# A change to a kernel

A Trainium2 kernel in raw Bass. Each change is traced through the code before it is run; then its result is given, and at the end why.

## The inputs

From the reference program:

~~~python
D_MODEL = 1024
BATCH = 1
SEQ = 512
DEPTH = 2
HEAD_DIM = 64
BLOCK = 128
EPS = 1e-6
NEG = -1e30
A_HEADS = 8
A_KV_HEADS = 2
IDX_HEADS = 8
IDX_DIM = 64
TOPK_MAX = 256
LRU_WIDTH = 512
LRU_BLOCKS = 8
CONV_WIDTH = 4
LRU_C = 8.0
C_HEADS = 8
Q_LORA = 256
KV_LORA = 128
QK_NOPE = 64
QK_ROPE = 32
V_DIM = 64
ROPE_THETA = 10000.0
D_HEADS = 8
D_KV_HEADS = 2
WINDOW = 128
N_BRANCH = 4
BRANCH_WIDTH = 512
N_ALIBI = A_HEADS + D_HEADS
D_FF = 2816
IN_SPLITS = (A_HEADS * HEAD_DIM, A_KV_HEADS * HEAD_DIM, A_KV_HEADS * HEAD_DIM,
             IDX_HEADS * IDX_DIM, IDX_DIM, IDX_HEADS,
             LRU_WIDTH, LRU_WIDTH,
             Q_LORA, KV_LORA + QK_ROPE,
             D_HEADS * HEAD_DIM, D_KV_HEADS * HEAD_DIM, D_KV_HEADS * HEAD_DIM,
             N_BRANCH * D_MODEL)
IN_WIDTH = sum(IN_SPLITS)
kernel_name = "hybrid_gated_dsa_rglru_mla_swa_macaron"
gather_rows = jax.vmap(lambda rows, idx: rows[idx])
~~~

The reference program's inputs, by name, type and shape:

~~~text
x: float32 [1, 512, 1024]
c: float32 [1, 1024]
w_ada: float32 [2, 1024, 9216]
b_ada: float32 [2, 9216]
norm_g: float32 [2, 6, 1024]
ffn1_w_in: float32 [2, 1024, 5632]
ffn1_w_out: float32 [2, 2816, 1024]
w_in: float32 [2, 1024, 7656]
conv_w: float32 [2, 4, 512]
conv_b: float32 [2, 512]
lru_wa: float32 [2, 8, 64, 64]
lru_ba: float32 [2, 512]
lru_wx: float32 [2, 8, 64, 64]
lru_bx: float32 [2, 512]
lru_lambda: float32 [2, 512]
mla_g_q: float32 [2, 256]
mla_g_kv: float32 [2, 128]
mla_w_uq: float32 [2, 256, 768]
mla_w_ukv: float32 [2, 128, 1024]
swa_sinks: float32 [2, 8]
w_branch: float32 [2, 4, 512, 1024]
w_out: float32 [2, 1024, 1024]
ffn2_w_in: float32 [2, 1024, 5632]
ffn2_w_out: float32 [2, 2816, 1024]
~~~

## The kernel

This version passes the check below. Parts that the changes do not touch are left out, as marked.

~~~python
from contextlib import ExitStack
import numpy as np
import concourse.bass as bass
from concourse import mybir
F32 = mybir.dt.float32
F32R = mybir.dt.float32r
ALU = mybir.AluOpType
ACT = mybir.ActivationFunctionType
AX_X = mybir.AxisListType.X
P = 128
DEPTH, D, T, FF = 2, 1024, 512, 2816
KD = D // P
TB = T // P
FT = FF // P
HEADS, HD = 8, 64
NOPE, ROPE = 64, 32
TOPK = min(256, T // 4)
NADA = 9
EPS = 1e-6
BIG = 1e30
A_SCALE = HD ** -0.5
C_SCALE = (NOPE + ROPE) ** -0.5
SLOPES = [2.0 ** (-8.0 * i / 16) for i in range(1, 17)]
SLOPE = {"D": SLOPES[:8], "A": SLOPES[8:]}
LRU_T = 512 // P
UNROLL = 4
RING, LEAD = 4, 3
_PAR = [("b_ada", NADA * KD), ("norm_g", 6 * KD), ("conv_w", 4 * LRU_T), ("conv_b", LRU_T), ("ba", LRU_T),
# ... lines 29 to 33 left out
NPAR = _at
ADA_ORDER = [2, 3, 4, 5, 6, 7, 8, 0, 1]
SLOT_OF = {c: i for i, c in enumerate(ADA_ORDER)}
TR_LAG, PV_LAG = 3, 4
VTOK_BANK = {"D": 7, "A": 3}
Y_LAG = HEADS - 1 + PV_LAG + 1
STEPS = HEADS * TB
NS = 3 * STEPS
STEPS_ALL = NS - HEADS + Y_LAG + 1
TOPK_STEPS = NS - HEADS - 4
S_SLOTS, PT_SLOTS = 4, 3
PARTS = 4
def mixer_schedule():
    def quarters(units):
        for it in units:
            for part in range(PARTS - 1):
                yield ("part", it, part)
            yield it
    def attention(fills, topk):
# ... lines 53 to 55 left out
        for st in range(STEPS_ALL):
# ... lines 57 to 62 left out
            if PV_LAG <= st < NS + PV_LAG and (st - PV_LAG) % 2:
                yield ("pv", st)
    def merge(n):
        for mp in range(KD // 2):
            yield ("gate", n, 2 * mp)
            yield ("gate", n, 2 * mp + 1)
            yield ("branch", n, mp)
    yield from [("in", "cq", 0), ("in", "cq", 1), ("in", "ckv", 0), ("in", "misc", 0), ("cstats",), ("in", "iq", 0),
                ("cbcast",), ("in", "iq", 1), ("cnorm",), ("in", "iq", 2), ("uq", 0), ("krope",), ("in", "iq", 3),
                ("qrope", 0), ("uq", 1), ("ukv",), ("wi",)]
    fill = list(quarters([("in", "dk", 0), ("in", "dv", 0)]))
    for n in range(HEADS * (TB - 1)):
        yield ("index", n // HEADS + 1, n % HEADS)
        if n % 3 == 2:
            yield fill.pop(0)
        if n == HEADS - 1:
            yield ("qrope", 1)
    rounds = [("topk", b, r) for b in range(1, TB) for r in range(TOPK // 8)]
    first = list(quarters([("in", "dq", j) for j in range(4)] + [("in", "aq", j) for j in range(4)] +
                        [("in", "ak", 0), ("in", "av", 0)]))
    third = list(quarters([*merge("D"), *[("in", "rx", j) for j in range(LRU_T)]]))
    second = list(quarters(merge("C")))
    yield from attention([(0, STEPS + 2, [*first[:2], ("vtok", "D"), *first[2:]]),
                          (STEPS + 2, 2 * STEPS + 4, [*second[:2], ("vtok", "A"), *second[2:]]),
                          (2 * STEPS + 4, STEPS_ALL, third)], rounds)
# ... lines 88 to 108 left out
MIXER = list(mixer_schedule())
BRANCHES = ["C", "D", "A", "B"]
Y_OF = {n: i % 2 for i, n in enumerate(BRANCHES)}
ATT = ["C", "D", "A"]
HEAD_AT = {"C": range(HEADS), "D": (0, 4, 1, 5, 2, 6, 3, 7), "A": (0, 4, 1, 5, 2, 6, 3, 7)}
PARTED = {it[1] for it in MIXER if it[0] == "part"}
UNIT_KINDS = ("in", "uq", "ukv", "gate", "branch", "out")
MIX_UNITS = [it for it in MIXER if it[0] in UNIT_KINDS]
U_BANK = {it: c for c, it in enumerate(it for it in MIXER if it[0] in ("in", "gate"))}
# ... lines 118 to 123 left out
V_USES = _d
FFN_UNITS = 2 * FT + FT
U_FFN = (0, FFN_UNITS + len(MIX_UNITS))
U_MIX = FFN_UNITS
UNITS = 2 * FFN_UNITS + len(MIX_UNITS)
U_OF = {it: U_MIX + i for i, it in enumerate(MIX_UNITS)}
ADA_FFN = (5, 3)
ADA_OUT = ADA_FFN[0]
ADA_GROUPS = KD
PE_ROWS = 2
ADA_ROWS = [[[], [0], [1], [2]], [[3], [4], [5, 6], [7]]]
ADA_LOADS = [[[], [0, 1], [2], [3]], [[4], [5], [6], [7]]]
C_IN = 32
def ada_chunks(l, f):
    return ADA_FFN[f] - (2 if f == 1 and l == DEPTH - 1 else 0)
def ends(l, n):
    return l == DEPTH - 1 and n == 2
class Signal:
    def __init__(self, sem, per_layer, start=0):
        self.sem, self.per_layer, self.start = sem, per_layer, start
    def at(self, l, n):
        return l * self.per_layer + (self.start + n)
def trunk_kernel(nc, stream, ada, ada0, pars, par0, cvec, ccol, consts, mixc, lruw, x_in, out):
    with ExitStack() as ctx:
        base = 16512
        marks = {}
        def at(name, shape, dt, where):
            return nc.alloc_sbuf_tensor_at(name, shape, dt, offset=base + where)
        K = 1024
        x = at("x", [P, TB, D], F32, 0)
        hH = at("h_high", [P, KD, T], F32R, 16 * K)
        hL = at("h_low", [P, KD, T], F32R, 32 * K)
# ... lines 156 to 159 left out
        M0 = 96 * K
# ... lines 161 to 172 left out
        silu_dram = nc.dram_tensor("silu_row", (1, D), F32, kind="Internal").ap()
# ... lines 174 to 177 left out
        gain_dram = nc.dram_tensor("post_gain_row", (1, D), F32, kind="Internal").ap()
        hu_act = at("h_full_act", [P, 2, 2 * P], F32, Z0 + 4 * K)
        junk = at("squares_out", [P, 2, T], mybir.dt.bfloat16, Z0 + 6 * K)
        yg0 = at("y_gain_0", [P, TB, T], F32, X0)
        yg1 = at("y_gain_1", [P, T], F32, X0 + 8 * K)
        hu = at("h_full", [P, 2, 2 * P], F32, X0 + 10 * K)
        yH = [at(f"y_high{i}", [P, 4, T], F32R, M0 + 16 * K * i) for i in range(2)]
        yL = [at(f"y_low{i}", [P, 4, T], F32R, M0 + 16 * K * i + 8 * K) for i in range(2)]
        qN = at("q_nope", [P, HEADS // 2, T], F32, M0 + 16 * K)
        qR = at("q_rope", [P, HEADS // 4, T], F32, M0 + 24 * K)
        kR = at("k_rope", [P, T], F32, M0 + 28 * K)
        kN = at("k_nope", [P, HEADS // 2, T], F32, M0 + 40 * K)
        vC = at("v_mla", [P, TB, T], F32, X0)
        q_raw = at("q_rope_raw", [P, T], F32, M0 + 30 * K)
        q_swap = at("q_rope_swapped", [P, T], F32, M0 + 38 * K)
        latent = at("latent", [P, 3, T], F32, M0 + 32 * K)
        merged = at("merged", [P, KD, T], F32, M0 + 32 * K)
        mH = at("merged_high", [P, KD, T], F32R, M0)
        mixcs = at("mixer_consts", [P, 4 * T + 2 * P], F32, M0 + 48 * K)
        dist, causal, rope_cos, rope_sin = (mixcs[:, i * T:(i + 1) * T] for i in range(4))
        window = mixcs[:, 4 * T:4 * T + 2 * P]
        S0 = M0 + 57 * K
        sq_kv = at("squares_kv", [P, T], F32, S0)
        latent_sq = [sq[:, 0], sq[:, 1], sq_kv[:, :]]
# ... lines 202 to 207 left out
        iq = at("iq", [P, 4, T], F32, V0)
# ... lines 209 to 221 left out
        PAD = 3
# ... lines 223 to 234 left out
        def tiny(name, n):
            small[name] = at(name, [P, n], F32, C0 + marks.setdefault("at", 0))
            marks["at"] += (4 * n + 31) // 32 * 32
            return small[name]
# ... lines 239 to 251 left out
        wi = tiny("wi", TB * 8)
# ... lines 253 to 265 left out
        bank = [ctx.enter_context(nc.psum_tensor(f"bank{i}", [P, T], F32)) for i in range(8)]
        def sig(name, per_layer, start=0):
            return Signal(ctx.enter_context(nc.semaphore(name)), per_layer, start)
# ... lines 269 to 299 left out
        NB = 3
        CN = 3
# ... lines 302 to 321 left out
        hua_ready = sig("h_full_act_ready", KD * NB)
# ... lines 323 to 328 left out
        u_evicted = sig("u_evicted", len(U_BANK), 2)
        v_evicted = sig("v_evicted", V_USES, 2)
        qn_evicted = sig("q_nope_evicted", HEADS // 2)
        qr_evicted = sig("q_rope_evicted", HEADS // 4)
        uq_done = sig("uq_done", 4)
        q_raw_ready = sig("q_rope_raw_ready", 2)
        q_swapped = sig("q_rope_swapped", 2 * 16 * 8)
        k_swapped = sig("k_rope_swapped", 16 * 2)
        kv_done = sig("kv_done", 7)
        kv_evicted = sig("kv_evicted", 8)
        kr_ready = sig("k_rope_ready", 1)
        wi_psum = sig("wi_psum", 1)
        wi_ready = sig("wi_ready", 1)
        NI = HEADS * (TB - 1)
# ... lines 343 to 377 left out
        def use_of(l, u):
            return (l * UNITS + u) % RING, (l * UNITS + u) // RING
        def split_high(eng, l, u, i=0):
            slot, n = use_of(l, u)
            eng.wait_ge(raw_full[slot].sem, raw_full[slot].at(0, 16 * (n + i + 1)))
            eng.wait_ge(unit_done[slot].sem, unit_done[slot].at(0, n + i))
            eng.activation(wH[:, slot], raw[:, slot], ACT.Copy).then_inc(hi_ready[slot].sem, 1)
        def split_low(eng, l, u, i=0):
            slot, n = use_of(l, u)
            eng.wait_ge(hi_ready[slot].sem, hi_ready[slot].at(0, n + i + 1))
            eng.tensor_tensor(wL[:, slot], raw[:, slot], wH[:, slot].bitcast(F32), ALU.subtract
                              ).then_inc(lo_ready[slot].sem, 1)
        def unit_ready(eng, l, u, i=0):
            slot, n = use_of(l, u)
            eng.wait_ge(lo_ready[slot].sem, lo_ready[slot].at(0, n + i + 1))
            return slot
        def wait_unit(eng, l, u, i=0):
            slot, n = use_of(l, u)
            eng.wait_ge(unit_done[slot].sem, unit_done[slot].at(0, n + i + 1))
        def product(eng, o, slot, col, rows, rhs_h, rhs_l, first, last):
            a, b = wH[rows, slot, col:col + P], wL[rows, slot, col:col + P]
            eng.matmul(o, a, rhs_h, start=first, stop=False)
            eng.matmul(o, a, rhs_l, start=False, stop=False)
            return eng.matmul(o, b, rhs_h, start=False, stop=last)
        def token_product(eng, o, slot, kt, lhs_h, lhs_l, first, last):
            a, b = wH[:, slot, kt * T:(kt + 1) * T], wL[:, slot, kt * T:(kt + 1) * T]
            eng.matmul(o, lhs_h, a, start=first, stop=False)
            eng.matmul(o, lhs_l, a, start=False, stop=False)
            return eng.matmul(o, lhs_h, b, start=False, stop=last)
        def h_at(n):
            return 2 * KD * (n + 1) + (CN if n == 1 else 0)
        H_C = 2 * KD * 2
        def wait_y(eng, l, n, tb, u_last):
            if tb < TB - 1:
                eng.wait_ge(y_done.sem, y_done.at(l, (TB - 1) * n + tb + 1))
            else:
                wait_unit(eng, l, u_last)
        block = ctx.enter_context(nc.Block())
        @block.sync
        def _(sp):
# ... lines 418 to 431 left out
            def load_unit(l, u, i=0):
                slot, n = use_of(l, u)
                if l * UNITS + u >= DEPTH * UNITS:
                    return
                sp.wait_ge(lo_ready[slot].sem, lo_ready[slot].at(0, n + i))
                src = stream[bass.ds(l * UNITS + u + RING * i, 1)]
                sp.dma_start(raw[:, slot], src.rearrange("a p n -> p (a n)")).then_inc(raw_full[slot].sem, 16)
            def load_ada(s, src, l, n):
                sp.wait_ge(ada_used.sem, ada_used.at(l, n + s - 1))
                sp.dma_start(ada_raw[:, s % 2], src.rearrange("a b p n -> p (a b n)")).then_inc(
                    ada_full[s % 2].sem, 16)
            sp.wait_ge(silu_ready.sem, 1)
            sp.dma_start(silu_dram, silu_start[0:1, :]).then_inc(silu_saved.sem, 16)
            sp.wait_ge(silu_saved.sem, 16)
            def save_gain(l, n):
                sp.wait_ge(gain_vec.sem, gain_vec.at(l, n + 1))
                sp.dma_start(gain_dram.rearrange("a (k p) -> p (a k)", p=P), vecC[:, :],
                             allow_slow_non_contiguous=True).then_inc(gain_saved.sem, 16)
            def load_gain(l, n):
                sp.wait_ge(gain_saved.sem, gain_saved.at(l, 16 * (n + 1)))
                sp.dma_start(gain[:, :], gain_dram.partition_broadcast(P)).then_inc(gain_ready.sem, 16)
            def swap_queries(l, u):
                sp.wait_ge(q_raw_ready.sem, q_raw_ready.at(l, u + 1))
                half = ROPE // 2
                for i in range(8):
                    sp.dma_start(q_swap[half * i:half * i + half, :], q_raw[half * (i ^ 1):half * (i ^ 1) + half, :]
                                 ).then_inc(q_swapped.sem, 16)
            def load_silu(l, f):
                sp.wait_ge(ada_free.sem, ada_free.at(l, f + 1))
                sp.dma_start(silu_c[:, :], silu_dram.partition_broadcast(P)).then_inc(silu_in.sem, 16)
            def load_chunk(l, f, i, opened=0):
                c = i + (ADA_OUT + 1) * f
                for half in range(2):
                    for j in range(4):
                        if half or j >= opened:
                            load_unit(l, U_FFN[f] + j + RING, 2 * i + half)
                        for s in ADA_LOADS[half][j]:
                            load_ada(s, ada[bass.ds(l * NADA + c, 1), s:s + 1], l, 8 * c)
# ... lines 470 to 510 left out
            for i in range(2 * TB):
                tb, half = i // 2, slice(T * (i % 2), T * (i % 2) + T)
                sp.wait_ge(x_ready.sem, x_ready.at(DEPTH - 1, 2 * TB * 2 + i + 1))
                sp.dma_start(out[:, tb, half], x[:, tb, half]).then_inc(stored.sem, 16)
            sp.wait_ge(stored.sem, 16 * 2 * TB)
        def keys(g):
            br, st = ATT[g // STEPS], g % STEPS
            b, h = st // HEADS, HEAD_AT[br][st % HEADS]
            k0 = max(0, b - 1) if br == "D" else 0
            return br, b, h, k0, b + 1 - k0
        def score_bank(g):
            return bank[(4, 5, 2, 3)[g % 4] if g < STEPS else 4 + g % 2]
        def y_block(st):
            return (st - Y_LAG) // HEADS if st >= Y_LAG and (st - Y_LAG) % HEADS == 0 else None
# ... lines 525 to 529 left out
            def rstd(l, n, tb):
                c = slice(tb, tb + 1)
                pool.wait_ge(msx_ready.sem, msx_ready.at(l, TB * n + tb + 1))
                pool.tensor_tensor(rsx[:, c], msx[:, c], mhalf[:, 0:1], ALU.pow).then_inc(rsx_ready.sem, 1)
            def closing(l, n):
                for tb in range(TB):
                    c = slice(tb, tb + 1)
                    pool.wait_ge(msy_ready.sem, msy_ready.at(l, TB * n + tb + 1))
                    pool.tensor_tensor(rsy[:, c], msy[:, c], mhalf[:, 0:1], ALU.pow).then_inc(rsy_ready.sem, 1)
                    if not ends(l, n):
                        rstd(l, n, tb)
            def reciprocals(l, g):
                _, b, h, _, _ = keys(g)
                c = 8 * (b % 2) + h
                pool.wait_ge(probs_ready.sem, probs_ready.at(l, g + 1))
                pool.tensor_tensor(recip[:, g % 8:g % 8 + 1], rsum[:, c:c + 1], mone, ALU.pow
                                   ).then_inc(recip_ready.sem, 1)
# ... lines 547 to 550 left out
                    def turn(i):
                        for pp in range(2):
                            pool.wait_ge(ffn_hi.sem, ffn_hi.at(l, f * FT + 2 * i + pp + 1))
                            m = bass.ds(2 * i + pp, 1)
                            pool.tensor_tensor(fL[:, m, :], act[:, pp:pp + 1, :], fH[:, m, :].bitcast(F32),
                                               ALU.subtract).then_inc(ffn_lo.sem, 1)
# ... lines 557 to 566 left out
        def bank_of(it):
            return bank[{"ckv": 2, "misc": 3}.get(it[1], U_BANK[it] % 2)]
        def evict(s, l, it, dst, scale=1.0):
            wait_unit(s, l, U_OF[it])
            s.activation(dst, bank_of(it)[:, :], ACT.Copy, scale=scale).then_inc(u_evicted.sem, 1)
        def merged_high(s, l, m0):
            for m in (m0, m0 + 1):
                s.wait_ge(merged_ready.sem, merged_ready.at(l, m + 1))
                s.activation(mH[:, m], merged[:, m], ACT.Copy).then_inc(mhi_ready.sem, 1)
        def merged_low(v, l, m0):
            for m in (m0, m0 + 1):
                v.wait_ge(mhi_ready.sem, mhi_ready.at(l, m + 1))
                op = v.tensor_tensor(mL[:, m], merged[:, m], mH[:, m].bitcast(F32), ALU.subtract)
            op.then_inc(mlo_ready.sem, 1)
        def scalar_mixer(s, l, split_high, squares_0):
            for it in MIXER:
# ... lines 583 to 586 left out
                if kind == "in":
# ... lines 588 to 613 left out
                    elif name == "dk":
                        s.wait_ge(qr_evicted.sem, qr_evicted.at(l, HEADS // 4))
                        s.wait_ge(kr_ready.sem, kr_ready.at(l, 1))
                        evict(s, l, it, dk[:, :])
# ... lines 618 to 642 left out
                elif kind == "cnorm":
                    for j in range(CN):
                        s.wait_ge(u_ready.sem, u_ready.at(l, j + 1))
                        s.activation(yH[0][:, j], tu[:, j % 2], ACT.Copy).then_inc(hh_ready.sem, 1)
                elif kind == "uq":
                    for i in range(2):
                        s.wait_ge(uq_done.sem, uq_done.at(l, 2 * it[1] + i + 1))
                        s.activation(qN[:, 2 * it[1] + i], bank[4 + i][:, :], ACT.Copy, scale=-C_SCALE
                                     ).then_inc(qn_evicted.sem, 1)
                    wait_unit(s, l, U_OF[it])
                    if it[1] == 1:
                        s.wait_ge(qr_evicted.sem, qr_evicted.at(l, 1))
                    s.activation(q_raw[:, :], bank[6 + it[1]][:, :], ACT.Copy, scale=-C_SCALE
                                 ).then_inc(q_raw_ready.sem, 1)
                elif kind == "ukv":
                    for t in range(8):
                        if t < 7:
                            s.wait_ge(kv_done.sem, kv_done.at(l, t + 1))
                        else:
                            wait_unit(s, l, U_OF[it])
                        src = bank[4 + t % 4]
                        if t < HEADS // 2:
                            s.activation(kN[:, t], src[:, :], ACT.Copy).then_inc(kv_evicted.sem, 1)
                        else:
                            s.activation(vC[:, t - HEADS // 2], src[:, :], ACT.Copy).then_inc(kv_evicted.sem, 1)
                elif kind == "index":
                    b, h = it[1], it[2]
# ... lines 670 to 681 left out
                elif kind == "att":
# ... lines 683 to 698 left out
                    if 1 <= st < NS + 1:
# ... lines 700 to 702 left out
                        s.activation(s_sb[:, g % S_SLOTS, 0:P * nk], s_sb[:, g % S_SLOTS, 0:P * nk], ACT.Copy,
                                     scale=recip[:, g % 8:g % 8 + 1]).then_inc(norm_ready.sem, 1)
                    if st < NS:
                        g = st
# ... lines 707 to 735 left out
                elif kind == "scan":
                    j = it[1]
                    s.wait_ge(yb_ready.sem, yb_ready.at(l, j + 1))
                    s.activation(yH[Y_OF["B"]][:, j], lru_v[:, j], ACT.Copy).then_inc(yhi_ready.sem, 1)
                elif kind == "split_merged":
                    merged_high(s, l, KD - 2)
# ... lines 742 to 745 left out
        def _(s):
            def squares_0(l, n, u):
                wait_unit(s, l, u)
                for tb in range(TB):
                    if tb > 1:
                        s.drain()
                    s.activation(junk[:, tb % 2], bank[4 + tb][:, :], ACT.Square, accum_out=ssq0[:, tb:tb + 1]
                                 ).then_inc(ssq0_ready.sem, 1)
            def squares_x(tb, half):
                s.activation(junk[:, half], x[:, tb, T * half:T * half + T], ACT.Square,
                             accum_out=sx[:, TB * half + tb:TB * half + tb + 1]).then_inc(sx_ready.sem, 1)
            def x_squares(l, n, tb):
                for half in range(2):
                    s.wait_ge(x_ready.sem, x_ready.at(l, 2 * (TB * n + tb) + half + 1))
                    squares_x(tb, half)
            def x_norm(l, n, tb):
                s.wait_ge(rsx_ready.sem, rsx_ready.at(l, TB * n + tb + 1))
                s.activation(xn[:, :, tb * P:(tb + 1) * P], x[:, tb].rearrange("p (k n) -> p k n", k=KD), ACT.Copy,
                             scale=rsx[:, tb:tb + 1]).then_inc(xn_ready.sem, 1)
            def closing(l, n, u_last):
                for tb in range(TB):
                    s.drain()
                    wait_y(s, l, n, tb, u_last)
                    s.activation(junk[:, 0], bank[tb][:, :], ACT.Square, accum_out=ssq1[:, tb:tb + 1]
                                 ).then_inc(ssq1_ready.sem, 1)
                    if ends(l, n):
                        continue
                    if tb >= 1:
                        x_norm(l, n, tb - 1)
                    if tb == 2:
                        split_high(s, l, u_last + 1)
                    if tb < TB - 1:
                        x_squares(l, n, tb)
                    if tb == 2:
                        split_high(s, l, u_last + 2)
                        split_high(s, l, u_last + 3)
            def opening(l, n, u_first):
                shift = shift_col(n % NB)
                def full(pair, j):
                    s.wait_ge(tr_ready.sem, tr_ready.at(l, KD * (n + 1) + 4 * pair + j // 2 + 1))
                    if j >= 6:
                        s.wait_ge(h_ready.sem, h_ready.at(l, h_at(n) + KD * pair + j - 3))
                    s.activation(hu_act[:, j % 2], bank[4 + j // 2][:, 2 * P * (j % 2):2 * P * (j % 2 + 1)],
                                 ACT.Identity, scale=vecA[:, j:j + 1], bias=shift(j)).then_inc(hua_ready.sem, 1)
                def high(pair, j):
                    done = KD // 2 * (2 * (n + 1) + pair) + 2 * (j // 4) + j % 2 + 1
                    if j % 4 < 2:
                        s.wait_ge(hu_ready.sem, hu_ready.at(l, done))
                        src = hu[:, j % 2]
                    else:
                        s.wait_ge(hua_ready.sem, hua_ready.at(l, done))
                        src = hu_act[:, j % 2]
                    s.activation(hH[:, j, 2 * P * pair:2 * P * (pair + 1)], src, ACT.Copy).then_inc(hh_ready.sem, 1)
                high(0, 0)
                high(0, 1)
                full(0, 2)
                high(0, 2)
                full(0, 3)
                high(0, 3)
                x_squares(l, n, TB - 1)
                full(0, 6)
                high(0, 4)
                high(0, 5)
                x_norm(l, n, TB - 1)
                high(0, 6)
                full(0, 7)
                high(0, 7)
                split_high(s, l, u_first + LEAD)
                full(1, 2)
                high(1, 0)
                high(1, 1)
                full(1, 3)
                high(1, 2)
                high(1, 3)
                full(1, 6)
                high(1, 4)
                high(1, 5)
                full(1, 7)
                high(1, 6)
                high(1, 7)
            def shift_col(which):
                c = SLOT_OF[[3, 6, 0][which]]
                return lambda j: mod[:, c * KD + j:c * KD + j + 1]
            s.wait_ge(consts_in.sem, 16 * 4)
            s.activation(skt[:, KD:2 * KD], skt[:, 0:KD], ACT.Tanh, scale=0.5).then_inc(c_tanh.sem, 1)
            s.activation(silu_start[:, :], c_row[:, :], ACT.Tanh, scale=0.5).then_inc(c_tanh.sem, 1)
            for tb in range(TB):
                s.wait_ge(x_loaded[tb].sem, 16)
# ... lines 834 to 838 left out
            for tb in range(2):
                s.activation(x_start[:, tb], x[:, tb], ACT.Copy, scale=rsx[:, tb:tb + 1]).then_inc(start_xn[0].sem, 1)
            split_high(s, 0, 0)
            for j in range(KD):
# ... lines 843 to 848 left out
                s.wait_ge(start_hu.sem, j + 1)
                s.activation(hH[:, j], tu[:, j % 2], ACT.Copy).then_inc(start_hh.sem, 1)
                if j == 0:
                    for u in range(1, LEAD):
                        split_high(s, 0, u)
            split_high(s, 0, LEAD)
            for l in range(DEPTH):
                if l > 0:
                    opening(l, -1, U_FFN[0])
                for f in range(2):
# ... lines 859 to 875 left out
                    if f == 0:
                        s.wait_ge(sp_in.sem, sp_in.at(l, 1))
                        s.activation(lt[1][:, :], lt[0][:, :], ACT.Exp, scale=-1.0).then_inc(sp_exp.sem, 1)
                    n = 2 * f
                    for q in range(FT - LEAD):
# ... lines 881 to 889 left out
        def pars_load(v, l):
            v.tensor_copy(parv[:, 0:NPAR], all_par[:, bass.ds(l, 1), :].rearrange("p a n -> p (a n)"))
            v.drain()
# ... lines 893 to 921 left out
        def vector_mixer(v, l, diagonal, normalise, gain_build, gains_0):
            kept = None
            for it in MIXER:
# ... lines 925 to 942 left out
                elif kind == "cbcast":
# ... lines 944 to 946 left out
                    diagonal(diag2[:, 1], TB).then_inc(diag2_ready.sem, 1)
                elif kind == "cnorm":
                    v.wait_ge(bc_ready.sem, bc_ready.at(l, 1))
                    normalise(l)
                elif kind == "qrope":
                    u = it[1]
                    v.wait_ge(q_raw_ready.sem, q_raw_ready.at(l, u + 1))
                    v.tensor_tensor(qR[:, u], q_raw[:, :], rope_cos, ALU.mult)
                    v.wait_ge(q_swapped.sem, q_swapped.at(l, 16 * 8 * (u + 1)))
                    v.tensor_tensor(q_swap[:, :], q_swap[:, :], rope_sin, ALU.mult)
                    v.drain()
                    v.tensor_tensor(qR[:, u], qR[:, u], q_swap[:, :], ALU.add).then_inc(qr_evicted.sem, 1)
                    v.drain()
                elif kind == "krope":
                    v.drain()
                    v.wait_ge(mixc_in.sem, mixc_in.at(l, 16))
                    v.wait_ge(u_evicted.sem, u_evicted.at(l, U_BANK[("in", "misc", 0)] + 1))
                    v.tensor_tensor(kR[64:96, :], misc[64:96, :], rope_cos[64:96, :], ALU.mult)
                    v.wait_ge(k_swapped.sem, k_swapped.at(l, 16 * 2))
                    v.tensor_tensor(k_swap[64:96, :], k_swap[64:96, :], rope_sin[64:96, :], ALU.mult)
# ... lines 967 to 1110 left out
        def y_low(v, l, st):
            blk = y_block(st)
            if blk is not None:
                v.wait_ge(yhi_ready.sem, yhi_ready.at(l, blk + 1))
                cols = slice(blk % TB * P, (blk % TB + 1) * P)
                i = Y_OF[ATT[blk // TB]]
                v.tensor_tensor(yL[i][:, :, cols], bank[7][:, :].rearrange("p (t n) -> p t n", t=4),
                                yH[i][:, :, cols].bitcast(F32), ALU.subtract).then_inc(ylo_ready.sem, 1)
        @block.vector
        def _(v):
            def diagonal(dst, col):
                return v.tensor_tensor(dst, ident[:, None, :].broadcast_to([P, TB, P]),
                                       rs[:, col:col + TB][:, :, None].broadcast_to([P, TB, P]), ALU.mult)
            def normalise(l):
                g = PAR["g_q"]
                def low(j):
                    v.wait_ge(hh_ready.sem, hh_ready.at(l, H_C + j + 1))
                    v.tensor_tensor(yL[0][:, j], tu[:, j % 2], yH[0][:, j].bitcast(F32), ALU.subtract
                                    ).then_inc(h_ready.sem, 1)
# ... lines 1130 to 1138 left out
            def shift_col(which):
                c = SLOT_OF[[3, 6, 0][which]]
                return lambda j: mod[:, c * KD + j:c * KD + j + 1]
            def pre_vector(which):
                c = SLOT_OF[[4, 7, 1][which]] * KD
                g = PAR["norm_g"] + [2, 4, 0][which] * KD
                v.scalar_tensor_tensor(vecA[:, :], mod[:, c:c + KD], 1.0, parv[:, g:g + KD], ALU.add, ALU.mult)
            def vectors(l, which):
                c = SLOT_OF[[2, 5, 8][which]] * KD
                g = PAR["norm_g"] + [1, 3, 5][which] * KD
                v.scalar_tensor_tensor(vecC[:, :], mod[:, c:c + KD], [0.5, 1.0, 0.5][which], parv[:, g:g + KD],
                                       ALU.mult, ALU.mult).then_inc(gain_vec.sem, 1)
                if not ends(l, which):
                    pre_vector(which)
            def gain_build(l, n):
                v.drain()
                if n != 1:
                    v.wait_ge(ffn_lo.sem, ffn_lo.at(l, (n // 2 + 1) * FT))
                vectors(l, n)
                v.drain()
            def gains_0(l, n):
                v.wait_ge(gain_ready.sem, gain_ready.at(l, 16 * (n + 1)))
                for tb in range(TB):
                    v.wait_ge(ssq0_ready.sem, ssq0_ready.at(l, TB * n + tb + 1))
                    v.tensor_tensor(yg0[:, tb], bank[4 + tb][:, :], gain[:, 0:T], ALU.mult)
                v.tensor_scalar(ssq0e, ssq0, 1.0 / D, 4 * EPS, ALU.mult, ALU.add)
                v.drain()
            def mean_x(l, n, tb):
                c = slice(tb, tb + 1)
                v.wait_ge(sx_ready.sem, sx_ready.at(l, 2 * (TB * n + tb) + 2))
                v.tensor_scalar(sxe[:, c], sx[:, c], 1.0 / D, EPS, ALU.mult, ALU.add)
                v.drain()
                v.scalar_tensor_tensor(msx[:, c], sx[:, TB + tb:TB + tb + 1], 1.0 / D, sxe[:, c], ALU.mult, ALU.add
                                       ).then_inc(msx_ready.sem, 1)
            def mean_y(l, n, tb):
                c = slice(tb, tb + 1)
                v.wait_ge(ssq1_ready.sem, ssq1_ready.at(l, TB * n + tb + 1))
                v.scalar_tensor_tensor(msy[:, c], ssq1[:, c], 1.0 / D, ssq0e[:, c], ALU.mult, ALU.add
                                       ).then_inc(msy_ready.sem, 1)
            def scaled_y(tb):
                v.tensor_tensor(yg1[:, :], bank[tb][:, :], gain[:, T:D], ALU.mult)
            def update_x(l, n, tb):
                c = slice(tb, tb + 1)
                v.wait_ge(rsy_ready.sem, rsy_ready.at(l, TB * n + tb + 1))
                for half, y in ((0, yg0[:, tb]), (1, yg1[:, :])):
                    xt = x[:, tb, T * half:T * half + T]
                    v.scalar_tensor_tensor(xt, y, rsy[:, c], xt, ALU.mult, ALU.add).then_inc(x_ready.sem, 1)
# ... lines 1186 to 1200 left out
                v.drain()
            def opening(l, n, u_first):
                shift = shift_col(n % NB)
                def low(pair, j):
                    cols = slice(2 * P * pair, 2 * P * (pair + 1))
                    v.wait_ge(hh_ready.sem, hh_ready.at(l, h_at(n) + KD * pair + j + 1))
                    v.tensor_tensor(hL[:, j, cols], (hu if j % 4 < 2 else hu_act)[:, j % 2],
                                    hH[:, j, cols].bitcast(F32), ALU.subtract).then_inc(h_ready.sem, 1)
                def full(pair, j):
                    if j % 2 == 0:
                        v.wait_ge(tr_ready.sem, tr_ready.at(l, KD * (n + 1) + 4 * pair + j // 2 + 1))
                    v.tensor_scalar(hu[:, j % 2], bank[4 + j // 2][:, 2 * P * (j % 2):2 * P * (j % 2 + 1)],
                                    vecA[:, j:j + 1], shift(j), ALU.mult, ALU.add).then_inc(hu_ready.sem, 1)
                mean_y(l, n, TB - 1)
                full(0, 0)
                full(0, 1)
                scaled_y(TB - 1)
                low(0, 0)
                low(0, 1)
                v.drain()
                update_x(l, n, TB - 1)
                v.drain()
                full(0, 4)
                low(0, 2)
                full(0, 5)
                low(0, 3)
                mean_x(l, n, TB - 1)
                for j in range(4, KD):
                    low(0, j)
                split_low(v, l, u_first + LEAD)
                v.drain()
                full(1, 0)
                full(1, 1)
                low(1, 0)
                low(1, 1)
                v.drain()
                full(1, 4)
                low(1, 2)
                full(1, 5)
                for j in range(3, KD):
                    low(1, j)
                v.drain()
            def ada_step(s):
                row = ada_raw[:, s % 2]
                v.tensor_tensor_reduce(row, row, silu_c[:, :], 1.0, 0.0, ALU.mult, ALU.add,
                                       mod_sum[:, s:s + 1]).then_inc(ada_used.sem, 1)
            for slot in range(RING):
                v.sem_inc(lo_ready[slot].sem, 1)
# ... lines 1249 to 1271 left out
            def start_low(j):
                v.wait_ge(start_hh.sem, j + 1)
                v.tensor_tensor(hL[:, j], tu[:, j % 2], hH[:, j].bitcast(F32), ALU.subtract).then_inc(start_h.sem, 1)
            for j in range(KD):
                v.wait_ge(ada_start_in[j].sem, 16)
# ... lines 1277 to 1309 left out
            for l in range(DEPTH):
# ... lines 1311 to 1315 left out
                for f in range(2):
                    u0 = U_FFN[f]
                    c0 = (ADA_OUT + 1) * f
                    def add_bias(c):
                        v.drain()
                        v.tensor_tensor(mod[:, bass.ds(c * KD, KD)], mod_sum[:, :],
                                        parv[:, bass.ds(PAR["b_ada"] + c * KD, KD)], ALU.add)
                        v.drain()
                    def turn(i, half=0, c=None, first=False):
                        def steps(group):
                            if c is not None:
                                for s in ADA_ROWS[half][group]:
                                    if s == 0:
                                        v.wait_ge(silu_in.sem, silu_in.at(l, 16 * (f + 1)))
                                    full = ada_full[s % 2]
                                    v.wait_ge(full.sem, full.at(l, 16 * (4 * c + s // 2 + 1)))
                                    ada_step(s)
                        for pp in range(2):
# ... lines 1334 to 1386 left out
            def step(q, kt, tb):
                a, j = q // half, q % half
                k = 2 * j + kt
                cols = slice(tb * P, (tb + 1) * P)
                return token_product(pe, bank[4 - 4 * a + tb][:, :], use_of(l, u0 + q)[0], kt, lhs_h[:, k, cols],
                                     lhs_l[:, k, cols], k == 0, k == units - 1)
# ... lines 1393 to 1414 left out
            def h_block(tb):
                pe.wait_ge(xn_ready.sem, xn_ready.at(l, TB * n + tb + 1))
                for j in range(KD):
                    at = 2 * P * (j % 2) + P * (tb % 2)
                    mm = pe.transpose(bank[4 + j // 2][:, at:at + P], xn[:, j, tb * P:(tb + 1) * P], ident[:, :])
                    if tb % 2 and j % 2:
                        mm.then_inc(tr_ready.sem, 1)
            def products(pair, k):
                cols = slice(2 * P * pair, 2 * P * (pair + 1))
                pe.wait_ge(h_ready.sem, h_ready.at(l, h_at(n) + KD * pair + k + 1))
                for j, slot in enumerate(slots):
                    mm = product(pe, bank[j][:, cols], slot, k * P, slice(0, P), hH[:, k, cols], hL[:, k, cols], k == 0,
                                 k == KD - 1)
                    if pair == 1 and k == KD - 1:
                        mm.then_inc(unit_done[slot].sem, 1)
# ... lines 1430 to 1443 left out
            def fill(count, b=0):
                for _ in range(count):
                    pe.matmul(bank[b][:, :], ident[:, :], c_row[:, 0:T], start=True, stop=True)
            def scale_row(j):
                pe.wait_ge(ada_start_in[j].sem, 16)
                if j >= 1:
                    pe.wait_ge(start_vec.sem, j)
                for k in range(KD):
                    mm = pe.matmul(bank[3][:, j:j + 1], ada_start[:, 2 * j + 1, k * P:(k + 1) * P], recip[:, k:k + 1],
                                   start=k == 0, stop=k == KD - 1)
                mm.then_inc(start_scale.sem, 1)
            def x_tile(j):
                if j >= 4:
                    pe.wait_ge(start_hu.sem, j - 3)
                for tb in range(TB):
                    mm = pe.transpose(bank[4 + j % 4][:, tb * P:(tb + 1) * P], x_start[:, tb, j * P:(j + 1) * P],
                                      ident[:, :])
                mm.then_inc(start_tr.sem, 1)
# ... lines 1462 to 1484 left out
        def tensor_mixer(pe, l):
            opening(pe, l, 0, [U_OF[it] for it in MIXER[:LEAD]])
            for it in MIXER[LEAD:]:
# ... lines 1488 to 1556 left out
                elif kind == "index":
                    b, h = it[1], it[2]
                    n = HEADS * (b - 1) + h
                    if n == 0:
                        pe.wait_ge(u_evicted.sem, u_evicted.at(l, U_BANK[("in", "iq", 3)] + 1))
                        pe.wait_ge(kv_evicted.sem, kv_evicted.at(l, 6))
                    if n == 2:
# ... lines 1564 to 1619 left out
                    def k_ready(k):
                        if k % 2 == 0:
                            pe.wait_ge(mlo_ready.sem, mlo_ready.at(l, k // 2 + 1))
                    def banks_1():
                        pe.wait_ge(v_evicted.sem, v_evicted.at(l, V_USES))
                        pe.wait_ge(u_evicted.sem, u_evicted.at(l, len(U_BANK)))
# ... lines 1626 to 1628 left out
        def tensor_attention(pe, l, st):
            if st < NS:
                g = st
                br, b, h, k0, nk = keys(g)
                if g == 0:
                    pe.wait_ge(relu_ready.sem, relu_ready.at(l, NI))
                    pe.wait_ge(kr_ready.sem, kr_ready.at(l, 1))
                    pe.wait_ge(qr_evicted.sem, qr_evicted.at(l, 2))
                elif g == STEPS:
                    pe.wait_ge(u_evicted.sem, u_evicted.at(l, U_BANK[("in", "dq", 3)] + 1))
# ... lines 1639 to 1697 left out
                    def turn(i, units=range(4)):
                        for j in units:
                            if j % 2 == 0:
                                pe.wait_ge(pair_done.sem, pair_done.at(l, f * FT + 2 * i + j // 2 - 1))
                            slot = unit_ready(pe, l, u0 + j, i)
                            for k in range(KD):
                                mm = product(pe, bank[j][:, :], slot, k * P, slice(0, P), hH[:, k], hL[:, k], k == 0,
                                             k == KD - 1)
                            mm.then_inc(unit_done[slot].sem, 1)
# ... lines 1707 to 1712 left out
                    def k_ready(k):
                        pe.wait_ge(ffn_lo.sem, ffn_lo.at(l, f * FT + k + 1))
                    def banks_1():
                        pe.wait_ge(pair_done.sem, pair_done.at(l, f * FT + FT))
# ... lines 1717 to 1719 left out
def _units(w_ffn_in, w_ffn_out):
    gu = w_ffn_in.reshape(KD, P, 2, FT, P).transpose(3, 2, 1, 0, 4).reshape(2 * FT, P, KD * P)
    wo = w_ffn_out.reshape(FT // 2, 2, P, 2, D // 2).transpose(3, 0, 2, 1, 4).reshape(FT, P, KD * P)
    return [gu, wo]
def _tile(w, cols):
    return w[:, cols].reshape(-1, P, len(cols)).transpose(1, 0, 2).reshape(1, P, -1)
def _mixer_units(w_in, w_uq, w_ukv, w_branch, w_out):
    splits = {}
    at = 0
# ... lines 1729 to 1735 left out
    def cols(name, j):
        s = splits
        if name == "misc":
            kr = s["c_kv"] + P
            return np.r_[s["i_k"] + r(64), kr + r(ROPE), np.tile(s["i_w"] + r(8), 4)]
        if name in ("aq", "dq"):
            return pairs(s[name[0] + "_q"], j)
        o = s[{"cq": "c_q", "ckv": "c_kv", "iq": "i_q", "ak": "a_k", "av": "a_v", "dk": "d_k", "dv": "d_v",
               "rx": "r_x", "rg": "r_g"}[name]]
        return o + P * j + r(P)
    branch_at = {n: i for i, n in enumerate("ABCD")}
    out = []
    for it in MIX_UNITS:
# ... lines 1749 to 1770 left out
def _feature_major(a):
    return np.ascontiguousarray(a).reshape(-1, P).T
def _constants():
# ... lines 1774 to 1779 left out
    half = ROPE // 2
# ... lines 1781 to 1783 left out
    rope_cos = np.tile(np.concatenate([cos, cos]), (4, 1))
    rope_sin = np.tile(np.concatenate([-sin, sin]), (4, 1))
    mixc = np.concatenate([dist, causal, rope_cos, rope_sin, window], axis=1)
    return np.concatenate([np.eye(P), np.ones((P, P))], axis=1).astype(np.float32), mixc.astype(np.float32)
def kernel(**inputs):
# ... lines 1789 to 1829 left out
    args = [nc.dram_tensor(k, v.shape, F32, kind="ExternalInput").ap() for k, v in arrays.items()]
    args.append(nc.dram_tensor("out", (P, TB, D), F32, kind="ExternalOutput").ap())
# ... lines 1832 to 1836 left out
~~~

## The check

Each version is built for the chip and then run in the instruction-level simulator with its race detector on. The run must end, and the outputs must be finite and agree with the reference within bounds. A version can fail by a data race, a semaphore race, a deadlock, NaN or inf, wrong values, a read of memory that it has not written, or a refusal by the build. The simulator fills memory that was never written with NaN and refuses most reads of bytes that still belong to an earlier tile. The race detector takes semaphore waits and drains, with what follows from them, as order. Queue order serves between TensorE's matmuls and transposes, except in the row-tile case below; on another engine it does not order a compute instruction's write after an earlier compute instruction's read, whatever the distance. It also counts as data races, when nothing orders them, two engines on one PSUM bank and 32-partition quadrant, reads included; two matmuls from different row tiles of one tiling mode into one bank and quadrant; and two Pool instructions in which different Q7 cores both read or both write the same 16 partitions, the cores being counted from each operand's start partition. A wait on an engine's compute instruction covers its earlier compute instructions. Most reads of SBUF or PSUM bytes last written under another tensor's name are refused, padding included.

## Change 1, to the kernel above

~~~diff
--- before.py
+++ after.py
@@ -68,15 +68,13 @@
             yield ("gate", n, 2 * mp + 1)
             yield ("branch", n, mp)
     yield from [("in", "cq", 0), ("in", "cq", 1), ("in", "ckv", 0), ("in", "misc", 0), ("cstats",), ("in", "iq", 0),
-                ("cbcast",), ("in", "iq", 1), ("cnorm",), ("in", "iq", 2), ("uq", 0), ("krope",), ("in", "iq", 3),
-                ("qrope", 0), ("uq", 1), ("ukv",), ("wi",)]
+                ("cbcast",), ("in", "iq", 1), ("cnorm",), ("in", "iq", 2), ("uq", 0), ("uq", 1), ("krope",), ("in", "iq", 3),
+                ("qrope", 0), ("ukv",), ("qrope", 1), ("wi",)]
     fill = list(quarters([("in", "dk", 0), ("in", "dv", 0)]))
     for n in range(HEADS * (TB - 1)):
         yield ("index", n // HEADS + 1, n % HEADS)
         if n % 3 == 2:
             yield fill.pop(0)
-        if n == HEADS - 1:
-            yield ("qrope", 1)
     rounds = [("topk", b, r) for b in range(1, TB) for r in range(TOPK // 8)]
     first = list(quarters([("in", "dq", j) for j in range(4)] + [("in", "aq", j) for j in range(4)] +
                         [("in", "ak", 0), ("in", "av", 0)]))
@@ -188,8 +186,8 @@
         kR = at("k_rope", [P, T], F32, M0 + 28 * K)
         kN = at("k_nope", [P, HEADS // 2, T], F32, M0 + 40 * K)
         vC = at("v_mla", [P, TB, T], F32, X0)
-        q_raw = at("q_rope_raw", [P, T], F32, M0 + 30 * K)
-        q_swap = at("q_rope_swapped", [P, T], F32, M0 + 38 * K)
+        q_raw = [at(f"q_rope_raw{i}", [P, T], F32, M0 + w * K) for i, w in enumerate((30, 32))]
+        q_swap = [at(f"q_rope_swapped{i}", [P, T], F32, M0 + w * K) for i, w in enumerate((38, 34))]
         latent = at("latent", [P, 3, T], F32, M0 + 32 * K)
         merged = at("merged", [P, KD, T], F32, M0 + 32 * K)
         mH = at("merged_high", [P, KD, T], F32R, M0)
@@ -454,7 +452,7 @@
                 sp.wait_ge(q_raw_ready.sem, q_raw_ready.at(l, u + 1))
                 half = ROPE // 2
                 for i in range(8):
-                    sp.dma_start(q_swap[half * i:half * i + half, :], q_raw[half * (i ^ 1):half * (i ^ 1) + half, :]
+                    sp.dma_start(q_swap[u][half * i:half * i + half, :], q_raw[u][half * (i ^ 1):half * (i ^ 1) + half, :]
                                  ).then_inc(q_swapped.sem, 16)
             def load_silu(l, f):
                 sp.wait_ge(ada_free.sem, ada_free.at(l, f + 1))
@@ -650,9 +648,7 @@
                         s.activation(qN[:, 2 * it[1] + i], bank[4 + i][:, :], ACT.Copy, scale=-C_SCALE
                                      ).then_inc(qn_evicted.sem, 1)
                     wait_unit(s, l, U_OF[it])
-                    if it[1] == 1:
-                        s.wait_ge(qr_evicted.sem, qr_evicted.at(l, 1))
-                    s.activation(q_raw[:, :], bank[6 + it[1]][:, :], ACT.Copy, scale=-C_SCALE
+                    s.activation(q_raw[it[1]][:, :], bank[6 + it[1]][:, :], ACT.Copy, scale=-C_SCALE
                                  ).then_inc(q_raw_ready.sem, 1)
                 elif kind == "ukv":
                     for t in range(8):
@@ -770,7 +766,7 @@
                                  ).then_inc(ssq1_ready.sem, 1)
                     if ends(l, n):
                         continue
-                    if tb >= 1:
+                    if tb in (1, 2):
                         x_norm(l, n, tb - 1)
                     if tb == 2:
                         split_high(s, l, u_last + 1)
@@ -783,46 +779,42 @@
                 shift = shift_col(n % NB)
                 def full(pair, j):
                     s.wait_ge(tr_ready.sem, tr_ready.at(l, KD * (n + 1) + 4 * pair + j // 2 + 1))
-                    if j >= 6:
+                    if j >= 4:
                         s.wait_ge(h_ready.sem, h_ready.at(l, h_at(n) + KD * pair + j - 3))
                     s.activation(hu_act[:, j % 2], bank[4 + j // 2][:, 2 * P * (j % 2):2 * P * (j % 2 + 1)],
                                  ACT.Identity, scale=vecA[:, j:j + 1], bias=shift(j)).then_inc(hua_ready.sem, 1)
                 def high(pair, j):
                     done = KD // 2 * (2 * (n + 1) + pair) + 2 * (j // 4) + j % 2 + 1
                     if j % 4 < 2:
+                        s.wait_ge(hua_ready.sem, hua_ready.at(l, done))
+                        src = hu_act[:, j % 2]
+                    else:
                         s.wait_ge(hu_ready.sem, hu_ready.at(l, done))
                         src = hu[:, j % 2]
-                    else:
-                        s.wait_ge(hua_ready.sem, hua_ready.at(l, done))
-                        src = hu_act[:, j % 2]
                     s.activation(hH[:, j, 2 * P * pair:2 * P * (pair + 1)], src, ACT.Copy).then_inc(hh_ready.sem, 1)
+                full(0, 0)
                 high(0, 0)
+                full(0, 1)
                 high(0, 1)
-                full(0, 2)
                 high(0, 2)
-                full(0, 3)
+                x_norm(l, n, TB - 2)
                 high(0, 3)
                 x_squares(l, n, TB - 1)
-                full(0, 6)
+                full(0, 4)
                 high(0, 4)
+                full(0, 5)
                 high(0, 5)
                 x_norm(l, n, TB - 1)
                 high(0, 6)
-                full(0, 7)
                 high(0, 7)
                 split_high(s, l, u_first + LEAD)
-                full(1, 2)
-                high(1, 0)
-                high(1, 1)
-                full(1, 3)
-                high(1, 2)
-                high(1, 3)
-                full(1, 6)
-                high(1, 4)
-                high(1, 5)
-                full(1, 7)
-                high(1, 6)
-                high(1, 7)
+                for j in (0, 4):
+                    full(1, j)
+                    high(1, j)
+                    full(1, j + 1)
+                    high(1, j + 1)
+                    high(1, j + 2)
+                    high(1, j + 3)
             def shift_col(which):
                 c = SLOT_OF[[3, 6, 0][which]]
                 return lambda j: mod[:, c * KD + j:c * KD + j + 1]
@@ -951,11 +943,11 @@
                 elif kind == "qrope":
                     u = it[1]
                     v.wait_ge(q_raw_ready.sem, q_raw_ready.at(l, u + 1))
-                    v.tensor_tensor(qR[:, u], q_raw[:, :], rope_cos, ALU.mult)
+                    v.tensor_tensor(qR[:, u], q_raw[u][:, :], rope_cos, ALU.mult)
                     v.wait_ge(q_swapped.sem, q_swapped.at(l, 16 * 8 * (u + 1)))
-                    v.tensor_tensor(q_swap[:, :], q_swap[:, :], rope_sin, ALU.mult)
-                    v.drain()
-                    v.tensor_tensor(qR[:, u], qR[:, u], q_swap[:, :], ALU.add).then_inc(qr_evicted.sem, 1)
+                    v.tensor_tensor(q_swap[u][:, :], q_swap[u][:, :], rope_sin, ALU.mult)
+                    v.drain()
+                    v.tensor_tensor(qR[:, u], qR[:, u], q_swap[u][:, :], ALU.add).then_inc(qr_evicted.sem, 1)
                     v.drain()
                 elif kind == "krope":
                     v.drain()
@@ -1204,7 +1196,7 @@
                 def low(pair, j):
                     cols = slice(2 * P * pair, 2 * P * (pair + 1))
                     v.wait_ge(hh_ready.sem, hh_ready.at(l, h_at(n) + KD * pair + j + 1))
-                    v.tensor_tensor(hL[:, j, cols], (hu if j % 4 < 2 else hu_act)[:, j % 2],
+                    v.tensor_tensor(hL[:, j, cols], (hu_act if j % 4 < 2 else hu)[:, j % 2],
                                     hH[:, j, cols].bitcast(F32), ALU.subtract).then_inc(h_ready.sem, 1)
                 def full(pair, j):
                     if j % 2 == 0:
@@ -1212,33 +1204,32 @@
                     v.tensor_scalar(hu[:, j % 2], bank[4 + j // 2][:, 2 * P * (j % 2):2 * P * (j % 2 + 1)],
                                     vecA[:, j:j + 1], shift(j), ALU.mult, ALU.add).then_inc(hu_ready.sem, 1)
                 mean_y(l, n, TB - 1)
-                full(0, 0)
-                full(0, 1)
+                full(0, 2)
+                low(0, 0)
+                full(0, 3)
+                low(0, 1)
                 scaled_y(TB - 1)
-                low(0, 0)
-                low(0, 1)
+                low(0, 2)
                 v.drain()
                 update_x(l, n, TB - 1)
+                low(0, 3)
                 v.drain()
-                full(0, 4)
-                low(0, 2)
-                full(0, 5)
-                low(0, 3)
+                full(0, 6)
+                low(0, 4)
+                full(0, 7)
+                low(0, 5)
                 mean_x(l, n, TB - 1)
-                for j in range(4, KD):
-                    low(0, j)
+                low(0, 6)
+                low(0, 7)
                 split_low(v, l, u_first + LEAD)
-                v.drain()
-                full(1, 0)
-                full(1, 1)
-                low(1, 0)
-                low(1, 1)
-                v.drain()
-                full(1, 4)
-                low(1, 2)
-                full(1, 5)
-                for j in range(3, KD):
+                for j in (0, 4):
+                    v.drain()
+                    full(1, j + 2)
                     low(1, j)
+                    full(1, j + 3)
+                    low(1, j + 1)
+                    low(1, j + 2)
+                    low(1, j + 3)
                 v.drain()
             def ada_step(s):
                 row = ada_raw[:, s % 2]
~~~

### Trace

1. Hunks in order.
- `mixer_schedule`: `("uq", 1)` moves to directly after `("uq", 0)`. `("qrope", 0)` still follows iq3, and `("qrope", 1)` moves from index step 7 to just before `wi`. Unit order changes with it.
- `q_raw`, `q_swap`: two tensors each, at M0+30K and 32K, and at M0+38K and 34K.
- `swap_queries`: uses index `u`; semaphore `q_swapped` is unchanged.
- Scalar `uq`: the wait on `qr_evicted` is removed, and the target becomes `q_raw[it[1]]`.
- Scalar `closing`: `x_norm` only at tb 1 and 2 (blocks 0 and 1).
- Scalar `opening`: takes `full` for j = 0, 1, 4, 5 through `hu_act`; `x_norm(TB - 2)` is placed after `high(0, 2)`.
- Vector `qrope`: indexed tensors, same semaphores.
- Vector `opening`: takes `full` for j = 2, 3, 6, 7 through `hu`, reordered.

2. New bytes: each [P, 512] F32 tensor is 2 KiB per partition. `latent` covers M0+32K to 38K, so `q_raw[1]` lies on `latent[:,0]` and `q_swap[1]` on `latent[:,1]`. Does a later read still want `latent`? `uq` multiplies the normalised cq halves, and vector's `low(j)` increments `h_ready` after the `tu` values exist. Scalar writes `q_raw[1]` after `wait_unit(s, l, U_OF[it])` for uq1. The body of `normalise` and the wait in PE's `uq` are left out, but the printed data flow needs latent 0 and 1 read before uq1 can finish. `merged` (32K to 48K) is written in the merges, much later than qrope 1. `q_raw[u]` is fully written by an activation, and eight 16-row DMAs fill all 128 rows of `q_swap[u]` before vector reads it. No fault is visible here.

3. Removed wait. Before, scalar at uq1 ran `s.wait_ge(qr_evicted.sem, qr_evicted.at(l, 1))`. That wait protected the single `q_raw`, but it also held back `q_raw_ready` = 2, and through it SP's second swap, until vector's qrope 0 had passed its `q_swapped` wait. With two buffers the data hazard is gone. What about the semaphore ordering?

4. Run `swap_queries` for l = 0. For u = 0, SP waits `q_raw_ready` ≥ 1 and issues eight DMAs, each adding 16 to `q_swapped`: 128 in all. For u = 1, SP waits `q_raw_ready` ≥ 2 and issues eight more on the same semaphore: 256 in all. Vector waits `q_swapped.at(0, 16 * 8 * 1)` = 128 in qrope 0 and 256 in qrope 1.

5. What brings `q_raw_ready` to 2 after the change? Scalar's uq1 body waits `uq_done` 3 and 4 and the uq1 unit, then writes `q_raw[1]` from bank 7. uq0 used bank 6. Banks 4 and 5 are reused from uq0, but scalar's own `qn_evicted` activations free them. None of these printed waits names `qr_evicted` or `q_swapped`.

6. Could vector order it indirectly? In vector's item order qrope 0 comes after uq1, krope and iq3. An operation placed behind qrope 0 in vector's stream cannot be a precondition of uq1's completion without holding that stage back; uq1's weight is split LEAD = 3 units ahead. If uq1 needed qrope 0, the printed lines would have to show it through `qr_evicted`, and the printed waits on that signal are at `dk`, g == 0 and the deleted line.

7. Could SP itself order it? Where SP calls `swap_queries` is left out. If the calls follow uq0 and uq1, only weight loads can stand between them. If they follow the qrope items, the ukv unit's `load_unit` stands between them; it waits `lo_ready` of a split done units before ukv, ahead of qrope 0 on vector. SP's queue order is not completion order: the Trainium skill's DMA page says completion is not FIFO per issuing engine. It also states that when two DMAs in flight share one semaphore, later early completions can fill the earlier wait's count, and advises one semaphore per in-flight slot.

8. A bad schedule: DMAs 0 to 6 of u = 0 give 112, DMA 7 still has engines outstanding, and u = 1's DMAs supply the last 16. Vector's wait for 128 passes and it reads `q_swap[0]`, with rows 112 to 127 possibly not landed. So the wait of 128 can be met by different sets of increments. That is a semaphore race, with a data race on `q_swap[0]` behind it. The kernel elsewhere keeps such streams apart: `raw_full[slot]`, `ada_full[s % 2]`.

9. `opening` runs before the mixer, so a fault there would come first. Deadlock? Scalar: full and high 0, full and high 1, high 2, x_norm 2, high 3, x_squares 3. Vector: full 2, low 0, full 3, low 1, scaled_y, low 2, drain, update_x 3, low 3. Low 2 needs high 2, which needs only vector's full 2. Low 3 needs high 3 behind x_norm 2, whose `rsx` comes from block 2's squares made in `closing`. x_squares 3 needs update_x 3, which needs only `rsy`. No cycle appears.

10. Buffers in `opening`: scalar's full(0,4) overwrites `hu_act[:,0]` after `h_ready` for low(0,0), value j − 3 = 1; full(0,5) waits for 2. Vector's full(0,6) overwrites `hu[:,0]` after low(0,2) and a drain; low(0,2) itself waited on scalar's high(0,2). full(0,7) follows low(0,3) and the second drain. For pair 1, full(1,4) waits `h_ready` 8 + 1, and a drain precedes full(1,6). Scalar's banks are 4 and 6 and vector's 5 and 7, so they stay disjoint.

11. Pair 1's full(1,0) has only `tr_ready`. It rests on PE's transposes of blocks 2 and 3 following every `h_ready` of pair 0; PE's order between them is left out. Counts in `high` stay right: j = 0, 1, 4, 5 give 1 to 4 on `hua_ready`, and 2, 3, 6, 7 give 1 to 4 on `hu_ready`. The deferred x_norm at n = −1 has index −4 + 2, which is block 2 of the previous layer's last closing.

12. Weighing: the opening rewrite closes as far as printed, and the aliased buffers are ordered. The fault expected is the shared `q_swapped`: removing the `qr_evicted` wait lets both swaps be in flight, so vector's wait for 128 is ambiguous. The detector should report a semaphore race in layer 0's mixer. The remaining doubt is the unseen call site on SP.

Verdict before the run: it fails with a semaphore race (chance of passing: 10 in 100).

### Result

The version failed with a semaphore race.

~~~text
SemaphoreRace: DVE (I-6435) waits for semaphore $188 q_rope_swapped >= 128, which can be met by SP (I-463) (incremented it to 16), SP (I-464) (incremented it to 32), SP (I-465) (incremented it to 48), SP (I-466) (incremented it to 64), SP (I-467) (incremented it to 80), SP (I-468) (incremented it to 96), SP (I-469) (incremented it to 112), SP (I-470) (incremented it to 128) and also by SP (I-469) (incremented it to 112), SP (I-470) (incremented it to 128), SP (I-474) (incremented it to 144), SP (I-475) (incremented it to 160), SP (I-476) (incremented it to 176), SP (I-477) (incremented it to 192), SP (I-478) (incremented it to 208), SP (I-479) (incremented it to 224): on hardware the wait may pass after either.
~~~

## Trying a fix

Step 8 found it: DVE (I-6435) is `qrope` 0's wait for 128; SP (I-463) to (I-470) are `q_swap[0]`'s eight DMAs, SP (I-474) to (I-479) belong to `q_swap[1]`. SP must complete the first eight before issuing the second; a wait in `swap_queries` needs no extra semaphore.

~~~diff
--- before.py
+++ after.py
@@ -451,4 +451,6 @@
             def swap_queries(l, u):
                 sp.wait_ge(q_raw_ready.sem, q_raw_ready.at(l, u + 1))
+                if u == 1:
+                    sp.wait_ge(q_swapped.sem, q_swapped.at(l, 16 * 8))
                 half = ROPE // 2
                 for i in range(8):
~~~

The second swap's increments now follow the eight that make up 128, so no other set can meet either wait. The new wait depends only on DMAs already issued by SP, so it adds no cycle, and no count or address changes. Both buffers and the deleted scalar wait stay as changed. The remaining risk is a later fault in left-out lines, such as a tensor on the reused `latent` bytes or the reordered opening; success is likely. Chance of passing: 85 in 100.

The patched version passed the check.

The run confirms that ordering the second swap's increments after the first eight closes the race; the patched version was not run on a chip. The patch cures the fault but adds more order than needed: the two swaps no longer overlap, and SP's later work in queue order also waits. "SP must complete the first eight before issuing the second" is too strong: a semaphore per swap would also serve, mended at `sig`, `then_inc` and vector's wait.

## Why change 1 failed

For a wait for at least a count that DMAs in flight make up, an uncounted DMA increment is safe only when it is ordered after that wait or after the increments that it counted. The message applies this rule, and the Trainium skill's DMA page describes the same hazard. Before the change, scalar's wait on `qr_evicted` supplied the order. A chip could be harmed too: the same page reports stale reads on trn2 from such sharing. This kernel's chip behaviour is not run.

The trace in hindsight. Steps 3, 4, 7 and 8 decided it: the removed wait, 128 of 256, and one shared semaphore. Step 8's case replaces one DMA; the message's replaces six, by the same mechanism.

Step 9 is false in "which needs only `rsy`": vector reaches `update_x` after `low(0, 0)` to `low(0, 2)`, which wait on `hh_ready`. The highs they need precede `x_squares` on scalar, so no cycle follows. Its "which needs only vector's full 2" leaves out, in the same way, scalar's `full` and `high` of j = 0 and 1 in front of high 2, which need `tr_ready`; that closes no cycle either.

Steps 5, 7 and 11 lean on left-out PE and SP lines. So does the try's statement that the new wait depends only on DMAs already issued by SP; the message's instruction numbers, with the first eight ahead of the second swap's, agree with it. The result settles step 12's doubt about the SP call site, since the second swap could run before the first wait passed. The patched version keeps the aliased `q_raw[1]` and `q_swap[1]` and the opening rewrite, which closes the doubts in steps 2 and 11 for the check.

To carry over. When a single buffer is split in two and the wait that guarded its reuse is dropped, check whether that wait also kept two groups of DMAs from being in flight on one semaphore; if so, and a wait counts the first group alone, each group needs its own semaphore, or the second group's increments must be ordered after the wait for the first, or after the increments that this wait counts.
